# A change to a kernel

A Trainium2 kernel in raw Bass. Each change is traced through the code before it is run; then its result is given, and at the end why.

## The inputs

From the reference program:

~~~python
D_MODEL = 1024
BATCH = 1
SEQ = 1024
DEPTH = 1
GRID_W = 64
CTX_LEN = 256
EPS = 1e-6
ROPE_THETA = 10000.0
Q_BLOCK = 128
BRANCH_WIDTH = D_MODEL // 2
N_BRANCH = 3
DA_HEADS = 4
DA_V_DIM = BRANCH_WIDTH // DA_HEADS
DA_QK_DIM = DA_V_DIM // 2
POOL_WINDOWS = (2, 4, 8, 16)
POOL_GROUPS = 4
POOL_GROUP = BRANCH_WIDTH // POOL_GROUPS
WA_HEAD_DIM = 64
WA_HEADS = BRANCH_WIDTH // WA_HEAD_DIM
WA_KV_HEADS = 2
WA_GROUP = WA_HEADS // WA_KV_HEADS
WA_WINDOW = 128
WA_BLOCK = 128
D_FF = ((8 * D_MODEL + 3 * 256 - 1) // (3 * 256)) * 256
IN_SPLITS = (
    DA_HEADS * 2 * DA_QK_DIM,
    DA_HEADS * 2 * DA_QK_DIM,
    DA_HEADS * DA_V_DIM,
    BRANCH_WIDTH,
    WA_HEADS * WA_HEAD_DIM,
    WA_KV_HEADS * WA_HEAD_DIM,
    WA_KV_HEADS * WA_HEAD_DIM,
    N_BRANCH * D_MODEL,
)
kernel_name = 'hybrid_diffattn_pool_swa_adaln_block'
_drawn_inputs = setup_inputs
def setup_inputs(seed: int = 0) -> dict:
    key = jax.random.key(seed)
    ks = jax.random.split(key, 17)
    def nrm(k, shape, s):
        return jax.random.normal(k, shape, jnp.float32) * s
    return {
        'x': nrm(ks[0], (BATCH, SEQ, D_MODEL), 1.0),
        'c': nrm(ks[1], (BATCH, D_MODEL), 1.0),
        'ctx': nrm(ks[2], (BATCH, CTX_LEN, D_MODEL), 1.0),
        'c_ctx': nrm(ks[3], (D_MODEL,), 1.0),
        'w_ada': nrm(ks[4], (DEPTH, D_MODEL, 6 * D_MODEL), 0.5 * D_MODEL ** -0.5),
        'b_ada': nrm(ks[5], (DEPTH, 6 * D_MODEL), 0.02),
        'norm_g': 1.0 + nrm(ks[6], (DEPTH, 4, D_MODEL), 0.02),
        'w_in': nrm(ks[7], (DEPTH, D_MODEL, IN_WIDTH), D_MODEL ** -0.5),
        'da_lambda': nrm(ks[8], (DEPTH, 4, DA_QK_DIM), 0.1),
        'da_subln_g': 1.0 + nrm(ks[9], (DEPTH, DA_V_DIM), 0.02),
        'pool_w': nrm(ks[10], (DEPTH, POOL_GROUPS, POOL_GROUP, POOL_GROUP), POOL_GROUP ** -0.5),
        'pool_scale': 1.0 + nrm(ks[11], (DEPTH, BRANCH_WIDTH), 0.02),
        'wa_sink': nrm(ks[12], (DEPTH, WA_HEADS), 0.5),
        'w_branch': nrm(ks[13], (DEPTH, N_BRANCH, BRANCH_WIDTH, D_MODEL), BRANCH_WIDTH ** -0.5),
        'w_out': nrm(ks[14], (DEPTH, D_MODEL, D_MODEL), D_MODEL ** -0.5),
        'w_ffn_in': nrm(ks[15], (DEPTH, D_MODEL, 2 * D_FF), D_MODEL ** -0.5),
        'w_ffn_out': nrm(ks[16], (DEPTH, D_FF, D_MODEL), D_FF ** -0.5),
    }
def setup_inputs(seed=0):
    import zlib
    import numpy as np
    out = dict(_drawn_inputs(seed))
    spreads = {}
    factors = {'norm_g': 4.145, 'da_lambda': 5.024, 'da_subln_g': 8.0, 'pool_scale': 8.0, 'wa_sink': 8.0}
    for name, (base, spread) in spreads.items():
        noise = np.random.default_rng([zlib.crc32(name.encode()), seed]).standard_normal(out[name].shape)
        drawn = base * np.exp(spread * noise) if base else spread * noise
        out[name] = jnp.asarray(drawn.astype(out[name].dtype))
    for name, factor in factors.items():
        out[name] = (out[name] * factor).astype(out[name].dtype)
    return out
~~~

## The kernel

This version passes the check below. Parts that the changes do not touch are left out, as marked.

~~~python
import math
from contextlib import ExitStack
import numpy as np
import concourse.bass as bass
from concourse import mybir
F32 = mybir.dt.float32
F32R = mybir.dt.float32r
ALU = mybir.AluOpType
ACT = mybir.ActivationFunctionType
AX = mybir.AxisListType
P = 128
D = 1024
SEQ = 1024
CTX = 256
TOK = SEQ + CTX
KC = D // P
TL = SEQ // P
TT = TOK // P
HALF = 512
NH = SEQ // HALF
GRID_W = 64
# ... lines 22 to 30 left out
BC = BW // P
POOL_WINDOWS = (2, 4, 8, 16)
D_FF = ((8 * D + 3 * 256 - 1) // (3 * 256)) * 256
# ... lines 34 to 37 left out
GW = 3 * P
# ... lines 39 to 44 left out
class Chain:
    def __init__(self, eng, sem, base=0):
        self.eng, self.sem, self.base, self.n = eng, sem, base, 0
    def did(self, ins):
        ins.then_inc(self.sem, 1)
        self.n += 1
    def settle(self):
        self.eng.wait_ge(self.sem, self.base + self.n)
    def link(self, ins):
        self.did(ins)
# ... lines 55 to 68 stand in the diff
        ada_b = sb("ada_b", [P, 48])
        norm_g = sb("norm_g", [P, 4, KC])
        mod = sb("mod", [P, 2 * KC, 2])
        A = sb("A", [P, KC, 2])
        lamv = sb("lamv", [P, 4, HD])
        lamp = sb("lamp", [P, 2, HD])
        lamd = sb("lamd", [P, 4])
# ... lines 76 to 85 stand in the diff
        @block.sync
        def _(sp):
            for dst, src in ((cond, io["cT"]), (ada_b, io["b_adaT"]), (norm_g, io["norm_gT"]), (ident, io["ident"]),
                             (sub_g, io["sub_g"])):
                sp.dma_start(dst[:], src).then_inc(small_in, 16)
            sp.dma_start(lamv[:].rearrange("p a b -> p (a b)"),
                         io["da_lambda"].to_broadcast([P, 4 * HD])).then_inc(small_in, 16)
            xv = io["x"].rearrange("(t p) d -> p t d", p=P)
            cv = io["ctx"].rearrange("(t p) d -> p t d", p=P)
# ... lines 95 to 115 stand in the diff
                    pe.wait_ge(full_ready, u - 3)
                for j, t in enumerate(CH[c]):
                    mm = pe.transpose(banks[u % 4][:, j * P:(j + 1) * P], xt[:, t, k * P:(k + 1) * P], ident[:])
                mm.then_inc(turned, 1)
        @block.scalar
        def _(act):
            act.wait_ge(small_in, 96)
            act.activation(econd[:], cond[:], ACT.Exp, scale=-1.0).then_inc(e_ready, 1)
            act.wait_ge(lam_dots, 1)
            act.activation(lamd[:, 2:4], lamd[:, 0:2], ACT.Exp).then_inc(lam_exp, 1)
            for t in range(TT):
                if t in (0, 4, 8):
                    act.wait_ge(x_in[t // 4], 16)
                if t:
                    act.wait_ge(sq_done, t)
                act.activation(junk[:], xt[:, t, :], ACT.Square, accum_out=ss[:, t:t + 1]).then_inc(sq_done, 1)
                if t == CH[t // 4][-1]:
                    act.wait_ge(mean_ready, t // 4 + 1)
                    act.activation(rs[:, t // 4 * 4:t + 1], ss[:, t // 4 * 4:t + 1], ACT.Sqrt).then_inc(rs_ready, 1)
            act.wait_ge(ab_ready, 2)
# ... lines 136 to 146 stand in the diff
            v.wait_ge(small_in, 96)
            v.wait_ge(e_ready, 1)
            ch.link(v.tensor_scalar(econd[:], econd[:], 1.0, None, ALU.add))
            ch.link(v.reciprocal(econd[:], econd[:]))
            v.tensor_tensor(silu[:].rearrange("p k c -> p c k"), cond[:], econd[:], ALU.mult).then_inc(silu_ready, 1)
            ch.link(v.tensor_tensor(keep["silu_x"][:], cond[:, 0, :], econd[:, 0, :], ALU.mult))
            for i in range(2):
                ins = v.tensor_tensor_reduce(out=lamp[:, i, :], in0=lamv[:, 2 * i, :], in1=lamv[:, 2 * i + 1, :],
                                             scale=1.0, scalar=0.0, op0=ALU.mult, op1=ALU.add,
# ... lines 156 to 158 left out
            ch.did(v.scalar_tensor_tensor(out=neg_lam[:], in0=lamd[:, 3:4], scalar=-LAM_INIT, in1=lamd[:, 2:3],
                                          op0=ALU.add, op1=ALU.subtract))
            ch.link(v.tensor_scalar(sub_g[:], sub_g[:], 1.0 - LAM_INIT, None, ALU.mult))
            for c in range(3):
                a, b = CH[c][0], CH[c][-1] + 1
                v.wait_ge(sq_done, b)
                v.tensor_scalar(ss[:, a:b], ss[:, a:b], 1.0 / D, EPS, ALU.mult, ALU.add).then_inc(mean_ready, 1)
                v.wait_ge(rs_ready, c + 1)
# ... lines 167 to 175 stand in the diff
                                       op0=ALU.add, op1=ALU.mult).then_inc(ab_ready, 1)
# ... lines 177 to 190 stand in the diff
        raw = [sb(f"raw{j}", [P, GW]) for j in range(2)]
        rot = sb("rot", [P, UNITS, HD])
# ... lines 193 to 199 stand in the diff
        st_out, v_out = [sem(f"pj_st_out{j}") for j in range(2)], [sem(f"pj_v_out{j}") for j in range(2)]
        def content(kind, t):
            if kind == "q":
                return 0, 6, False
# ... lines 204 to 207 left out
        LAST = 2
# ... lines 209 to 211 left out
            return (it * 2 + j) * (TT // 2) + t // 2
        CR = 2
        block = ctx.enter_context(nc.Block())
        @block.sync
# ... lines 216 to 223 stand in the diff
                        sp.wait_ge(w_lo_ready, (it * 2 + j + 1) * KC)
                        sp.dma_start(w_raw[j][:], io["w_tok"][it * 2 + j + 2]).then_inc(w_in[j], 16)
                    for t in range(tiles(kind)):
                        col, units, has_v = content(kind, t)
                        skip = 4 - units if kind == "kv" else 0
                        if has_v:
                            sp.wait_ge(raw_ready, item(it, j, t) + 1 + 4)
                            sp.dma_start(io["vals"][it * 2 + j, t], raw[t % 2][:, 2 * P:GW]).then_inc(v_out[t % 2], 16)
# ... lines 232 to 234 left out
            with sp.Fori(0, LAST) as it:
                turn(it, LOOP_KINDS, lambda j: io["stacks_da"][it * 2 + j], True)
            turn(LAST, LAST_KINDS, lambda j: io["stacks_wa"][4 * j:4 * j + 4 + 2 * j], False)
            for s in range(2):
                sp.wait_ge(st_out[s], 16 * (uses(LAST, 1, TL) + 1))
                sp.wait_ge(v_out[s], 16 * (uses(LAST, 1, 0) + 1))
        @block.tensor
        def _(pe):
            def accumulate(it, j, t, kind):
                col, units, has_v = content(kind, t)
# ... lines 245 to 250 stand in the diff
            def turn_units(it, j, t, kind):
                col, units, has_v = content(kind, t)
                pe.wait_ge(cut_ready, item(it, j, t) + 1 + CR)
                pe.wait_ge(st_ready, item(it, j, t) + 1)
                for u in range(units):
                    mm = pe.transpose(banks[4 + 2 * (t % 2) + u // 4][:, (u % 4) * P:(u % 4 + 1) * P],
                                      cut[t % 2][:, u, :, :].rearrange("p a d -> p (a d)").bitcast(F32), ident[:])
                mm.then_inc(turned, 1)
# ... lines 259 to 266 stand in the diff
                        turn_units(it, jj, tt, kk)
                turn_units(it, j, t, kind)
            pe.sem_inc(turned, CR)
            with pe.Fori(0, LAST) as it:
                turn(it, LOOP_KINDS)
            turn(LAST, LAST_KINDS)
        @block.scalar
        def _(act):
            def weight_hi(group, slot, k, landed):
                act.wait_ge(w_in[slot], landed)
                act.activation(w_hi[slot][:, k, :], w_raw[slot][:, k, :], ACT.Copy).then_inc(w_hi_ready, 1)
            def copy_units(it, j, t, kind):
                col, units, has_v = content(kind, t)
                act.wait_ge(turned, item(it, j, t) + 1 + CR)
# ... lines 281 to 288 left out
            def turn(it, kinds, more):
                todo = [(j, t, kind) for j, kind in enumerate(kinds) for t in range(tiles(kind))]
                for i, (j, t, kind) in enumerate(todo):
# ... lines 292 to 295 left out
                    act.activation(raw[t % 2][:, col:GW], banks[(2 * j + t) % 4][:, col:GW], ACT.Copy).then_inc(raw_ready, 1)
# ... lines 297 to 305 left out
                act.sem_inc(st_out[s], 16)
                act.sem_inc(v_out[s], 16)
            for k in range(KC):
                weight_hi(0, 0, k, 16)
# ... lines 310 to 325 stand in the diff
                col, units, has_v = content(kind, t)
                src, c = raw[t % 2], cut[t % 2]
                v.wait_ge(raw_ready, item(it, j, t) + 1 + 4)
                v.wait_ge(turned, item(it, j, t) + 1)
                x = src[:, col:col + units * HD].rearrange("p (u d) -> p u d", d=HD)
                if t < TL:
# ... lines 332 to 334 left out
                    ch.did(v.tensor_tensor(rot[:, 0:units, :], x, cs, ALU.mult))
                    ch.did(v.tensor_tensor(swp[:, 0:units, 0:HD:2], x[:, :, 1:HD:2], sn[:, :, 0:HD:2], ALU.mult))
                    ch.link(v.tensor_tensor(swp[:, 0:units, 1:HD:2], x[:, :, 0:HD:2], sn[:, :, 1:HD:2], ALU.mult))
                    x = rot[:, 0:units, :]
                    ch.link(v.tensor_tensor(x, x, swp[:, 0:units, :], ALU.add))
                ch.did(v.tensor_copy(c[:, 0:units, 0, :], x))
                ch.settle()
                v.tensor_tensor(c[:, 0:units, 1, :], x, c[:, 0:units, 0, :].bitcast(F32), ALU.subtract)\
# ... lines 343 to 348 stand in the diff
                for j, kind in enumerate(kinds):
                    for t in range(tiles(kind)):
                        cut_tile(ch, it, j, t, kind)
                return ch.n
            with v.Fori(0, LAST) as it:
                assert turn(it, LOOP_KINDS) == OWN
            turn(LAST, LAST_KINDS)
# ... lines 356 to 361 left out
        mm = pe.matmul(out, sl, mh, start=False, stop=last)
    return mm
def features(nc, sem, banks, io, keep):
    h_hi, h_lo, psum = keep["h_hi"], keep["h_lo"], keep["psum"]
# ... lines 366 to 371 left out
    PIECES = 4 * D // AC
    A_TURNS = PIECES // 4
    with ExitStack() as ctx:
        sb = lambda n, s, d=F32: ctx.enter_context(nc.sbuf_tensor(n, s, d))
        w_raw = [sb(f"f_raw{j}", [P, KC, P]) for j in range(2)]
        w_hi = [sb(f"f_hi{j}", [P, KC, P], F32R) for j in range(2)]
        w_lo = [sb(f"f_lo{j}", [P, KC, P], F32R) for j in range(2)]
        gst = [sb(f"gst{j}", [P, HALF]) for j in range(2)]
# ... lines 380 to 393 left out
        w_in, piece_in = [sem(f"ft_w_in{j}") for j in range(2)], [sem(f"ft_piece_in{j}") for j in range(2)]
        w_hi_ready, w_lo_ready, acc_done, taken = sem("ft_w_hi"), sem("ft_w_lo"), sem("ft_acc"), sem("ft_taken")
# ... lines 396 to 401 left out
        block = ctx.enter_context(nc.Block())
        @block.sync
        def _(sp):
            for j in range(2):
                sp.dma_start(w_raw[j][:], io["w_feat"][j]).then_inc(w_in[j], 16)
            for dst, src in ((pw, io["pool_w"]), (pscale, io["pool_scaleT"]), (badaT, io["b_adaT"]), (ngT, io["norm_gT"])):
                sp.dma_start(dst[:], src).then_inc(small_in, 16)
            def load_w(f, slot):
                sp.wait_ge(w_lo_ready, f - 1)
                sp.dma_start(w_raw[slot][:], io["w_feat"][f]).then_inc(w_in[slot], 16)
            def load_piece(q, slot):
                sp.wait_ge(piece_used, q + 1)
                sp.dma_start(piece[slot][:], io["w_ada"].rearrange("(k p) n -> p k n", p=P)
                             .rearrange("p k (a n) -> a p k n", n=AC)[2 * D // AC + q]).then_inc(piece_in[slot], 16)
            def store_gate(f):
                for n in range(NH):
                    sp.wait_ge(gst_ready, (f - G) * NH + n + 1)
                    sp.dma_start(gates[f - G][:, n * HALF:(n + 1) * HALF], gst[n][:]).then_inc(gst_out[n], 16)
# ... lines 420 to 445 left out
            for i in range(2):
                if i:
                    sp.wait_ge(row_used, 1)
                sp.dma_start(brow[:], io["b_ada"][0:1, (2 + 3 * i) * D:(3 + 3 * i) * D].to_broadcast([P, D])).then_inc(row_in, 16)
                sp.dma_start(grow[:], io["norm_g"][1 + 2 * i:2 + 2 * i, :].to_broadcast([P, D])).then_inc(row_in, 16)
# ... lines 451 to 456 left out
        def _(pe):
            def tile(f, slot):
                pe.wait_ge(w_lo_ready, f + 1)
# ... lines 460 to 496 left out
        def _(act):
            def weight_hi(f, slot, landed):
                act.wait_ge(w_in[slot], landed)
                act.wait_ge(acc_done, f + 1)
                act.activation(w_hi[slot][:], w_raw[slot][:], ACT.Copy).then_inc(w_hi_ready, 1)
# ... lines 502 to 536 left out
        def _(pool):
            with pool.Fori(0, TILES // 2) as it:
                for j in range(2):
                    pool.wait_ge(w_hi_ready, it * 2 + j + 1)
                    nc.gpsimd.tensor_tensor(w_lo[j][:], w_raw[j][:], w_hi[j][:].bitcast(F32),
                                            ALU.subtract).then_inc(w_lo_ready, 1)
        @block.vector
        def _(v):
# ... lines 545 to 551 left out
            v.tensor_tensor(pw_lo[:], pw[:], pw_hi[:].bitcast(F32), ALU.subtract).then_inc(pw_ready, 1)
            for g, w in enumerate(POOL_WINDOWS):
# ... lines 554 to 569 left out
                v.tensor_tensor(pl_lo[:], other[:, 0:SEQ], pl_hi[:].bitcast(F32), ALU.subtract).then_inc(pooled, 1)
# ... lines 571 to 575 left out
            with v.Fori(0, A_TURNS) as it:
                own = Chain(v, dve, it * (4 * (KC - 1)) + n0)
                for q in range(4):
# ... lines 579 to 581 left out
                    for k in range(1, KC):
                        ins = v.scalar_tensor_tensor(out=out, in0=piece[q % 2][:, k, :], scalar=silu_x[:, k:k + 1], in1=out,
# ... lines 584 to 600 left out
def diff(nc, sem, banks, io, keep):
    psum, ident, neg_lam, o, ss = keep["psum"], keep["ident"], keep["neg_lam"], keep["o"], keep["o_ss"]
# ... lines 603 to 605 left out
    with ExitStack() as ctx:
        sb = lambda n, s, d=F32: ctx.enter_context(nc.sbuf_tensor(n, s, d))
# ... lines 608 to 623 left out
        turned, free = ([sem(f"da_{n}{b}") for b in range(2)] for n in ("turned", "free"))
# ... lines 625 to 628 left out
        def slot(it, i, what):
            n = 3 * (i - LAG_TURN) + RING.index(what)
            return n % 2, it * USES + n // 2
        block = ctx.enter_context(nc.Block())
        @block.sync
        def _(sp):
            def load_head(h):
                j = h % 2
                src = io["stacks_da"][h]
                for dst, s in ((q_st[j][:], src[0:2, :, 0:SEQ]), (k_st[j][:], src[2:4])):
                    sp.dma_start(dst.bitcast(F32), s.rearrange("s p n -> p s n")).then_inc(head_in[j], 16)
                for a0, b0 in ((0, HD), (HD, 0)):
                    sp.dma_start(k_sw[j][a0:a0 + HD].bitcast(F32),
                                 src[2:4, b0:b0 + HD].rearrange("s p n -> p s n")).then_inc(head_in[j], 16)
                sp.dma_start(val[j][:], io["vals"][h].rearrange("t p n -> p t n")).then_inc(head_in[j], 16)
            load_head(0)
            load_head(1)
            for j in range(2):
                sp.wait_ge(av_done, TL * (j + 1))
                load_head(2 + j)
# ... lines 649 to 784 left out
def window(nc, sem, banks, io, keep):
    psum, ident, y_hi, y_lo = keep["psum"], keep["ident"], keep["y_hi"], keep["y_lo"]
    o_da, ss, sub_g = keep["o"], keep["o_ss"], keep["sub_g"]
    UN = 2 * TL
# ... lines 789 to 791 left out
    with ExitStack() as ctx:
        sb = lambda n, s, d=F32: ctx.enter_context(nc.sbuf_tensor(n, s, d))
# ... lines 794 to 811 left out
        turned, free = ([sem(f"wa_{n}{b}") for b in range(4)] for n in ("turned", "free"))
# ... lines 813 to 830 left out
        def slot(kv, what, u, part=0):
            n = ring[what, u, part]
            return n % 4, kv * PER_BANK + n // 4
        block = ctx.enter_context(nc.Block())
# ... lines 835 to 932 left out
        def _(act):
# ... lines 934 to 963 left out
            for g in range(GROUPS):
                act.wait_ge(da_turned, g + 1)
                act.activation(y_hi[0][:, g // NH, g % NH * HALF:(g % NH + 1) * HALF], banks[g % 4], ACT.Copy,
                               scale=sub_g[:, 0:1]).then_inc(ya_hi_ready, 1)
# ... lines 968 to 982 left out
        def _(pool):
            for n in range(BC):
                pool.wait_ge(yb_hi_ready, n + 1)
                nc.gpsimd.tensor_tensor(y_lo[1][:, n, :], y_in[n % 2][:], y_hi[1][:, n, :].bitcast(F32),
                                        ALU.subtract).then_inc(yb_lo_ready, 1)
# ... lines 988 to 1074 left out
def merge(nc, sem, banks, io, keep):
    y_hi, y_lo, m = keep["y_hi"], keep["y_lo"], keep["m"]
    psum = keep["psum"]
    WN = 3 * BC * P
    with ExitStack() as ctx:
        sb = lambda n, s, d=F32: ctx.enter_context(nc.sbuf_tensor(n, s, d))
        w_raw = [sb(f"b_raw{j}", [P, 3, BC, P]) for j in range(2)]
        w_hi = [sb(f"b_hi{j}", [P, 3, BC, P], F32R) for j in range(2)]
        w_lo = [sb(f"b_lo{j}", [P, 3, BC, P], F32R) for j in range(2)]
        g = [sb(f"b_g{j}", [P, 3, SEQ]) for j in range(2)]
        tmp = sb("b_tmp", [P, SEQ])
        w_in, g_in = [sem(f"mg_w_in{j}") for j in range(2)], [sem(f"mg_g_in{j}") for j in range(2)]
        w_hi_ready, w_lo_ready, acc_done, m_ready, taken, dve = (sem(f"mg_{n}") for n in
# ... lines 1088 to 1090 left out
        block = ctx.enter_context(nc.Block())
        @block.sync
        def _(sp):
            def load(i, j):
                sp.dma_start(w_raw[j][:], io["w_br"][i]).then_inc(w_in[j], 16)
                sp.dma_start(g[j][:], gates[i]).then_inc(g_in[j], 16)
            load(0, 0)
            load(1, 1)
            with sp.Fori(0, TURNS - 1) as it:
                for j in range(2):
                    sp.wait_ge(w_lo_ready, it * 2 + j + 1)
                    sp.wait_ge(m_ready, it * 2 + j + 1)
                    load(it * 2 + j + 2, j)
        @block.tensor
        def _(pe):
            def tile(t, j, phase):
                pe.wait_ge(w_lo_ready, t + 1)
                for i in range(3):
                    r = (3 * phase + i) % 4
                    pe.wait_ge(taken, t * 3 + i + 1)
                    for k in range(BC):
                        mm = wide_product(pe, [banks[2 * r + n] for n in range(NH)],
                                          (w_hi[j][:, i, k, :], w_lo[j][:, i, k, :]),
                                          [(y_hi[i][:, k, n * HALF:(n + 1) * HALF], y_lo[i][:, k, n * HALF:(n + 1) * HALF])
                                           for n in range(NH)], k == 0, k == BC - 1)
                    mm.then_inc(acc_done, 1)
            with pe.Fori(0, TURNS // 2) as it:
                for q in range(4):
                    tile(it * 4 + q, q % 2, q)
        @block.scalar
        def _(act):
            with act.Fori(0, TURNS) as it:
                for j in range(2):
                    act.wait_ge(w_in[j], it * 16 + 16)
                    act.wait_ge(acc_done, (it * 2 + j) * 3 + 1)
                    act.activation(w_hi[j][:], w_raw[j][:], ACT.Copy).then_inc(w_hi_ready, 1)
        @block.gpsimd
        def _(pool):
            with pool.Fori(0, TURNS) as it:
                for j in range(2):
                    pool.wait_ge(w_hi_ready, it * 2 + j + 1)
                    nc.gpsimd.tensor_tensor(w_lo[j][:], w_raw[j][:], w_hi[j][:].bitcast(F32),
                                            ALU.subtract).then_inc(w_lo_ready, 1)
        @block.vector
        def _(v):
# ... lines 1136 to 1138 left out
            with v.Fori(0, TURNS // 2) as it:
                ch = Chain(v, dve, it * OWN)
                for q in range(4):
# ... lines 1142 to 1144 left out
                    for i in range(3):
                        r = (3 * q + i) % 4
                        v.wait_ge(acc_done, t * 3 + i + 8)
                        ins = v.tensor_tensor(out if i == 0 else tmp[:], psum[:, 2 * r * HALF:2 * (r + 1) * HALF],
# ... lines 1149 to 1157 left out
def residual(nc, sem, banks, io, keep):
    psum, ident, m, h_hi, h_lo = keep["psum"], keep["ident"], keep["m"], keep["h2_hi"], keep["h2_lo"]
    A2, B2, row = keep["A2"], keep["B2"], keep["gate_row"][0]
    with ExitStack() as ctx:
        sb = lambda n, s, d=F32: ctx.enter_context(nc.sbuf_tensor(n, s, d))
        w_raw = [sb(f"o_raw{j}", [P, D]) for j in range(2)]
        w_hi, w_lo = sb("o_hi", [P, KC, D], F32R), sb("o_lo", [P, KC, D], F32R)
# ... lines 1165 to 1167 left out
        full = sb("o_full", [P, KC, P])
        ss, rs = sb("o_ss", [P, 2, 2]), sb("o_rs", [P, 2, 2])
        w_in, x_in, x_out = ([sem(f"rs_{n}{j}") for j in range(2)] for n in ("w_in", "x_in", "x_out"))
        w_hi_ready, w_lo_ready, m_hi_ready, m_lo_ready = (sem(f"rs_{n}") for n in ("w_hi", "w_lo", "m_hi", "m_lo"))
        acc_done, ss_ready, mean_ready, root_ready, taken = (sem(f"rs_{n}") for n in ("acc", "ss", "mean", "root", "taken"))
        x_ready, xn_ready, turned, full_ready, h_ready, dve = (sem(f"rs_{n}") for n in ("x", "xn", "turned", "full", "h", "dve"))
        block = ctx.enter_context(nc.Block())
        @block.sync
        def _(sp):
            for k in range(KC):
                if k >= 2:
                    sp.wait_ge(w_lo_ready, k - 1)
                sp.dma_start(w_raw[k % 2][:], io["w_out"][k * P:(k + 1) * P, :]).then_inc(w_in[k % 2], 16)
            for t in range(TL):
                if t >= 2:
                    sp.wait_ge(x_out[t % 2], 16 * (t // 2))
                    sp.wait_ge(xn_ready, t - 1)
                sp.dma_start(x[t % 2][:], io["x"][t * P:(t + 1) * P, :]).then_inc(x_in[t % 2], 16)
                if t:
                    sp.wait_ge(x_ready, t)
                    sp.dma_start(io["x_mid"][t - 1], x[(t - 1) % 2][:]).then_inc(x_out[(t - 1) % 2], 16)
            sp.wait_ge(x_ready, TL)
            sp.dma_start(io["x_mid"][TL - 1], x[(TL - 1) % 2][:]).then_inc(x_out[(TL - 1) % 2], 16)
            for j in range(2):
                sp.wait_ge(x_out[j], 16 * TL // 2)
# ... lines 1193 to 1250 left out
        def _(pool):
            def cut_m(t):
                pool.wait_ge(m_hi_ready, t + 1)
                nc.gpsimd.tensor_tensor(m_lo[t % 2][:], m[:, :, t * P:(t + 1) * P], m_hi[t % 2][:].bitcast(F32),
                                        ALU.subtract).then_inc(m_lo_ready, 1)
            for t in range(TL):
                cut_m(t)
        @block.vector
        def _(v):
# ... lines 1260 to 1263 left out
            for t in range(TL):
# ... lines 1265 to 1285 left out
                v.tensor_tensor(h_lo[at], full[:], h_hi[at].bitcast(F32), ALU.subtract).then_inc(h_ready, 1)
def ffn_in(nc, sem, banks, io, keep):
    psum, h_hi, h_lo, f = keep["psum"], keep["h2_hi"], keep["h2_lo"], keep["f"]
    DEPTH = 4
    TURNS = 2 * FC // DEPTH
    with ExitStack() as ctx:
        sb = lambda n, s, d=F32: ctx.enter_context(nc.sbuf_tensor(n, s, d))
        w_raw = [sb(f"i_raw{j}", [P, KC, P]) for j in range(2)]
        w_hi = [sb(f"i_hi{j}", [P, KC, P], F32R) for j in range(2)]
        w_lo = [sb(f"i_lo{j}", [P, KC, P], F32R) for j in range(2)]
        act_g = [sb(f"i_act{j}", [P, HALF]) for j in range(2)]
        w_in = [sem(f"fi_w_in{j}") for j in range(2)]
        w_hi_ready, w_lo_ready, acc_done, silu_ready, f_ready = (sem(f"fi_{n}") for n in ("w_hi", "w_lo", "acc", "silu", "f"))
        w_ff = io["w_ff"]
        block = ctx.enter_context(nc.Block())
        @block.sync
        def _(sp):
            for j in range(2):
                sp.dma_start(w_raw[j][:], w_ff[0, j]).then_inc(w_in[j], 16)
            with sp.Fori(1, FC) as m:
                for j in range(2):
                    sp.wait_ge(w_lo_ready, m * 2 + j - 1)
                    sp.dma_start(w_raw[j][:], w_ff[m, j]).then_inc(w_in[j], 16)
        @block.tensor
        def _(pe):
            with pe.Fori(0, TURNS) as it:
                for b in range(DEPTH):
                    pe.wait_ge(w_lo_ready, it * DEPTH + b + 1)
                    if b % 2 == 0:
                        pe.wait_ge(f_ready, it * DEPTH + b + 1)
                    for k in range(KC):
                        mm = wide_product(pe, [banks[2 * b + n] for n in range(NH)],
                                          (w_hi[b % 2][:, k, :], w_lo[b % 2][:, k, :]),
                                          [(h_hi[:, k, n * HALF:(n + 1) * HALF], h_lo[:, k, n * HALF:(n + 1) * HALF])
                                           for n in range(NH)], k == 0, k == KC - 1)
                    mm.then_inc(acc_done, 1)
        @block.scalar
        def _(act):
            def weight_hi(b, slot, landed):
                act.wait_ge(w_in[slot], landed)
                act.wait_ge(acc_done, b + 1)
                act.activation(w_hi[slot][:], w_raw[slot][:], ACT.Copy).then_inc(w_hi_ready, 1)
            def silu(it, b):
                act.wait_ge(acc_done, it * DEPTH + b + 3)
                for n in range(NH):
                    act.wait_ge(f_ready, it * DEPTH + b + n + 3)
                    act.activation(act_g[n][:], banks[2 * b + n], ACT.Silu).then_inc(silu_ready, 1)
            def turn(it, more):
                for b in range(DEPTH):
                    if b % 2 == 0:
                        silu(it, b)
                    if b < 2 or more:
                        weight_hi(it * DEPTH + b + 2, b % 2, (it * 2 + b // 2 + 1) * 16 + 16)
            weight_hi(0, 0, 16)
            weight_hi(1, 1, 16)
            with act.Fori(0, TURNS - 1) as it:
                turn(it, True)
            turn(TURNS - 1, False)
        @block.gpsimd
        def _(pool):
            with pool.Fori(0, FC) as m:
                for j in range(2):
                    pool.wait_ge(w_hi_ready, m * 2 + j + 1)
                    nc.gpsimd.tensor_tensor(w_lo[j][:], w_raw[j][:], w_hi[j][:].bitcast(F32),
                                            ALU.subtract).then_inc(w_lo_ready, 1)
        @block.vector
        def _(v):
            v.sem_inc(f_ready, 4)
            v.sem_inc(acc_done, 2)
            with v.Fori(0, TURNS) as it:
                for b in range(1, DEPTH, 2):
                    v.wait_ge(acc_done, it * DEPTH + b + 3)
                    for n in range(NH):
                        v.wait_ge(silu_ready, it * DEPTH + b + n)
                        v.tensor_tensor(f[:, it * 2 + b // 2, n * HALF:(n + 1) * HALF], banks[2 * b + n], act_g[n][:],
                                        ALU.mult).then_inc(f_ready, 1)
def ffn_out(nc, sem, banks, io, keep):
    psum, f, row = keep["psum"], keep["f"], keep["gate_row"][1]
    T = 4
    with ExitStack() as ctx:
        sb = lambda n, s, d=F32: ctx.enter_context(nc.sbuf_tensor(n, s, d))
        w_raw = [sb(f"u_raw{j}", [P, D]) for j in range(2)]
        w_hi, w_lo = ([sb(f"u_{n}{j}", [P, D], F32R) for j in range(2)] for n in ("hi", "lo"))
# ... lines 1369 to 1373 left out
        w_in, x_in = [sem(f"fo_w_in{j}") for j in range(2)], sem("fo_x_in")
        w_hi_ready, w_lo_ready, f_hi_ready, f_lo_ready, acc_k, acc_done = (
            sem(f"fo_{n}") for n in ("w_hi", "w_lo", "f_hi", "f_lo", "acc_k", "acc"))
# ... lines 1377 to 1379 left out
        block = ctx.enter_context(nc.Block())
        @block.sync
        def _(sp):
            w_out = io["w_ffn_out"].rearrange("(k p) n -> k p n", p=P)
            def load_x(c):
                for t in range(T):
                    sp.dma_start(x[t][:], io["x_mid"][c * T + t]).then_inc(x_in, 16)
            load_x(0)
            for j in range(2):
                sp.dma_start(w_raw[j][:], w_out[j]).then_inc(w_in[j], 16)
            for c in range(NH):
                with sp.Fori(0, FC // 2 - 1) as it:
                    for j in range(2):
                        sp.wait_ge(w_lo_ready, it * 2 + (j + c * FC + 1))
                        sp.dma_start(w_raw[j][:], w_out[it * 2 + j + 2]).then_inc(w_in[j], 16)
                if c + 1 < NH:
                    for j in range(2):
                        sp.wait_ge(w_lo_ready, c * FC + FC - 1 + j)
                        sp.dma_start(w_raw[j][:], w_out[j]).then_inc(w_in[j], 16)
# ... lines 1399 to 1405 left out
        def _(pe):
            def chunk(step, j, first, last):
                pe.wait_ge(w_lo_ready, step + 1)
# ... lines 1409 to 1430 left out
        def _(act):
            def cut(step, c, k, j, landed):
                act.wait_ge(w_in[j], landed)
# ... lines 1434 to 1436 left out
                act.activation(w_hi[j][:], w_raw[j][:], ACT.Copy).then_inc(w_hi_ready, 1)
                act.activation(f_hi[j][:], f[:, k, c * HALF:(c + 1) * HALF], ACT.Copy).then_inc(f_hi_ready, 1)
            def copy_out(c):
                for t in range(T):
# ... lines 1441 to 1443 left out
                    act.activation(y[t][:], psum[:, 2 * t * HALF:2 * (t + 1) * HALF], ACT.Copy).then_inc(y_copied, 1)
# ... lines 1445 to 1467 left out
        def _(pool):
            for c in range(NH):
                with pool.Fori(0, FC // 2) as it:
                    for j in range(2):
                        pool.wait_ge(f_hi_ready, it * 2 + (c * FC + j + 1))
                        nc.gpsimd.tensor_tensor(f_lo[j][:], f[:, it * 2 + j, c * HALF:(c + 1) * HALF], f_hi[j][:].bitcast(F32),
                                                ALU.subtract).then_inc(f_lo_ready, 1)
        @block.vector
        def _(v):
            def weight_lo(step, j):
                v.wait_ge(w_hi_ready, step + 1)
                v.tensor_tensor(w_lo[j][:], w_raw[j][:], w_hi[j][:].bitcast(F32), ALU.subtract).then_inc(w_lo_ready, 1)
            ch = Chain(v, dve)
            for k in range(2):
                weight_lo(k, k)
            for c in range(NH):
                with v.Fori(1, FC // 2) as it:
                    for j in range(2):
                        weight_lo(it * 2 + (c * FC + j), j)
                if c + 1 < NH:
                    for k in range(2):
                        weight_lo((c + 1) * FC + k, k)
                v.wait_ge(ss_ready, T * (c + 1))
                v.tensor_scalar(ss[:], ss[:], 1.0 / D, EPS, ALU.mult, ALU.add).then_inc(mean_ready, 1)
                v.wait_ge(root_ready, c + 1)
                ch.link(v.reciprocal(ss[:], ss[:]))
                v.wait_ge(x_in, 16 * T * (c + 1))
                for t in range(T):
                    ch.link(v.scalar_tensor_tensor(out=y[t][:], in0=y[t][:], scalar=ss[:, t:t + 1], in1=row[:], op0=ALU.mult,
                                                   op1=ALU.mult))
                    v.tensor_tensor(y[t][:], y[t][:], x[t][:], ALU.add).then_inc(out_ready, 1)
def tables():
    f = np.float32
    rows = SEQ // GRID_W
    row = np.repeat(np.arange(rows, dtype=f), GRID_W)
# ... lines 1503 to 1518 left out
def lay_out(x, c, ctx, c_ctx, w_ada, b_ada, norm_g, w_in, da_lambda, da_subln_g, pool_w, pool_scale, wa_sink,
            w_branch, w_out, w_ffn_in, w_ffn_out):
    a = lambda v: np.ascontiguousarray(v)
    w = np.asarray(w_in)[0]
# ... lines 1523 to 1525 left out
    groups += [[(qw0 + 6 * HD, P), (kw0, P), (vw0, P)], [(qw0, GW)]]
    chunks = lambda m: m.reshape(m.shape[0] // P, P, -1).transpose(1, 0, 2)
    w_tok = a(np.stack([chunks(np.concatenate([w[:, s:s + n] for s, n in g], axis=1)) for g in groups]))
# ... lines 1529 to 1533 left out
    return {
# ... lines 1535 to 1537 left out
        "w_tok": w_tok, "w_feat": w_feat, "da_lambda": a(np.asarray(da_lambda)[0].reshape(1, -1)),
# ... lines 1539 to 1542 left out
SCRATCH = {"stacks_da": [DA_HEADS, 4, P, TOK], "stacks_wa": [10, P, TOK], "vals": [DA_HEADS + 1, TT, P, P],
           "gates": [3, KC, P, SEQ], "yb": [BC, P, SEQ], "x_mid": [TL, P, D]}
def program(nc, io, upto=99):
    with ExitStack() as ctx:
        taken = []
        def sem(name):
            taken.append(nc.alloc_semaphore(name=name))
            return taken[-1]
        tensor = lambda stack, n, s, d=F32, side="left": stack.enter_context(nc.sbuf_tensor(n, s, d, side=side))
        psum = ctx.enter_context(nc.psum_tensor("psum", [P, 8 * HALF], F32))
        banks = [psum[:, i * HALF:(i + 1) * HALF] for i in range(8)]
        keep = {"psum": psum, "silu_x": tensor(ctx, "silu_x", [P, KC]), "ident": tensor(ctx, "ident", [P, P]),
                "neg_lam": tensor(ctx, "neg_lam", [P, 1]), "sub_g": tensor(ctx, "sub_g_sb", [P, 1]),
                "gate_row": [tensor(ctx, f"gate_row{i}", [P, D]) for i in range(2)],
                "A2": tensor(ctx, "A2", [P, KC]), "B2": tensor(ctx, "B2", [P, KC])}
# ... lines 1558 to 1566 stand in the diff
            return
        o_stack = ctx.enter_context(ExitStack())
        keep["o"] = tensor(o_stack, "o", [P, DA_HEADS * TL, P], F32, "right")
        keep["o_ss"] = tensor(o_stack, "o_squares", [P, DA_HEADS * TL], F32, "right")
        diff(nc, sem, banks, io, keep)
        if upto < 5:
# ... lines 1573 to 1575 left out
        with ExitStack() as ys, ExitStack() as ms:
# ... lines 1577 to 1580 left out
            keep["m"] = tensor(ms, "m", [P, KC, SEQ], F32, "right")
            if upto >= 6:
                merge(nc, sem, banks, io, keep)
            ys.close()
            with ExitStack() as h2:
                keep["h2_hi"] = tensor(h2, "h2_hi", [P, KC, SEQ], F32R)
                keep["h2_lo"] = tensor(h2, "h2_lo", [P, KC, SEQ], F32R)
                if upto >= 7:
                    residual(nc, sem, banks, io, keep)
                ms.close()
                keep["f"] = tensor(ctx, "f", [P, FC, SEQ], F32, "right")
                if upto >= 8:
                    ffn_in(nc, sem, banks, io, keep)
        if upto >= 9:
# ... lines 1595 to 1601 left out
    io = {k: nc.dram_tensor(f"in_{k}", a.shape, mybir.dt.from_np(a.dtype), kind="ExternalInput").ap()
          for k, a in laid.items()}
    for k, shape in SCRATCH.items():
        io[k] = nc.dram_tensor(f"{k}_dram", shape, F32, kind="Internal").ap()
# ... lines 1606 to 1609 left out
~~~

## The check

Each version is built for the chip and then run in the instruction-level simulator with its race detector on. The run must end, and the outputs must be finite and agree with the reference within bounds. A version can fail by a data race, a semaphore race, a deadlock, NaN or inf, wrong values, a read of memory that it has not written, or a refusal by the build. The simulator fills memory that was never written with NaN and refuses most reads of bytes that still belong to an earlier tile.

## Change 1, to the kernel above

~~~diff
--- before.py
+++ after.py
@@ -55,14 +55,17 @@
         self.settle()
 def prepare(nc, sem, banks, io, keep):
     h_hi, h_lo, ident, neg_lam, sub_g = keep["h_hi"], keep["h_lo"], keep["ident"], keep["neg_lam"], keep["sub_g"]
-    ADA = 4
+    AW = 256
+    ADA, BUFS = 2 * D // AW, 4
     UN = [(c, k) for c in range(3) for k in range(KC)]
     with ExitStack() as ctx:
         sb = lambda n, s, d=F32: ctx.enter_context(nc.sbuf_tensor(n, s, d))
         xt = sb("xt", [P, TT, D])
-        ada = [sb(f"ada{j}", [P, KC, HALF]) for j in range(ADA)]
+        ada = [sb(f"ada{j}", [P, KC, AW]) for j in range(BUFS)]
         junk = sb("junk", [P, D])
-        full = sb("full", [P, 2, HALF])
+        full = sb("full", [P, 4, HALF])
+        row = sb("ada_row", [2, 2 * D])
+        rows = keep["psum"][0:2, 4 * HALF:8 * HALF]
         cond = sb("cond", [P, 2, KC])
         econd = sb("econd", [P, 2, KC])
         silu = sb("silu", [P, KC, 2])
@@ -76,10 +79,12 @@
         ss = sb("ss", [P, TT])
         rs = sb("rs", [P, TT])
         small_in, x_in = sem("pr_small_in"), [sem(f"pr_x_in{j}") for j in range(3)]
-        ada_in = [sem(f"pr_ada_in{j}") for j in range(ADA)]
-        e_ready, silu_ready, ada_done, ab_ready = sem("pr_e"), sem("pr_silu"), sem("pr_ada_done"), sem("pr_ab")
+        ada_in = [sem(f"pr_ada_in{j}") for j in range(BUFS)]
+        e_ready, silu_ready, ada_used, ab_ready = sem("pr_e"), sem("pr_silu"), sem("pr_ada_used"), sem("pr_ab")
+        row_ready, ada_turned = sem("pr_row"), sem("pr_ada_turned")
         sq_done, mean_ready, rs_ready, xn_ready = sem("pr_sq"), sem("pr_mean"), sem("pr_rs"), sem("pr_xn")
-        turned, full_ready, h_ready, dve, act_own = sem("pr_turned"), sem("pr_full"), sem("pr_h"), sem("pr_dve"), sem("pr_act")
+        turned, full_ready, hi_ready, dve = sem("pr_turned"), sem("pr_full"), sem("pr_hi"), sem("pr_dve")
+        lo_ready = [sem(f"pr_lo{j}") for j in range(2)]
         lam_dots, lam_exp = sem("pr_lam_dots"), sem("pr_lam_exp")
         CH = [range(0, 4), range(4, 8), range(8, 10)]
         block = ctx.enter_context(nc.Block())
@@ -95,21 +100,27 @@
             av = io["w_ada"].rearrange("(k p) n -> p k n", p=P)
             sp.dma_start(xt[:, 0:4, :], xv[:, 0:4, :]).then_inc(x_in[0], 16)
             for j in range(ADA):
-                sp.dma_start(ada[j][:], av[:, :, j * HALF:(j + 1) * HALF]).then_inc(ada_in[j], 16)
-                if j == 1:
+                if j >= BUFS:
+                    sp.wait_ge(ada_used, j - BUFS + 1)
+                sp.dma_start(ada[j % BUFS][:], av[:, :, j * AW:(j + 1) * AW]).then_inc(ada_in[j % BUFS], 16)
+                if j == ADA - 3:
                     sp.dma_start(xt[:, 4:8, :], xv[:, 4:8, :]).then_inc(x_in[1], 16)
-                    sp.dma_start(xt[:, 8:10, :], cv).then_inc(x_in[2], 16)
+            sp.dma_start(xt[:, 8:10, :], cv).then_inc(x_in[2], 16)
+            for j in range(2):
+                sp.dma_start(keep["w_raw"][j][:], io["w_tok"][j]).then_inc(keep["w_in"][j], 16)
         @block.tensor
         def _(pe):
             pe.wait_ge(silu_ready, 1)
             for j in range(ADA):
-                pe.wait_ge(ada_in[j], 16)
-                for b in range(4):
-                    n = 4 * j + b
-                    for k in range(KC):
-                        mm = pe.matmul(banks[7][:, 2 * n:2 * n + 2], ada[j][:, k, b * P:(b + 1) * P], silu[:, k, :],
-                                       start=(k == 0), stop=(k == KC - 1))
-            mm.then_inc(ada_done, 1)
+                pe.wait_ge(ada_in[j % BUFS], 16 * (j // BUFS + 1))
+                for k in range(KC):
+                    mm = pe.matmul(rows[:, j * AW:(j + 1) * AW], silu[:, k, :], ada[j % BUFS][:, k, :], start=(k == 0),
+                                   stop=(k == KC - 1))
+                mm.then_inc(ada_used, 1)
+            pe.wait_ge(row_ready, ADA)
+            for n in range(2 * KC):
+                mm = pe.transpose(banks[4][:, 2 * n:2 * n + 2], row[:, n * P:(n + 1) * P], ident[0:2, 0:2])
+            mm.then_inc(ada_turned, 1)
             for u, (c, k) in enumerate(UN):
                 pe.wait_ge(xn_ready, [4, 8, 10][c])
                 if u >= 4:
@@ -136,11 +147,21 @@
             for u, (c, k) in enumerate(UN):
                 w = len(CH[c]) * P
                 act.wait_ge(turned, u + 1)
-                if u >= 2:
-                    act.wait_ge(h_ready, u - 1)
+                if u >= 4:
+                    act.wait_ge(lo_ready[u % 2], u // 2 - 1)
                 i = 1 if c == 2 else 0
-                act.activation(full[:, u % 2, 0:w], banks[u % 4][:, 0:w], ACT.Identity, scale=A[:, k, i:i + 1],
+                act.activation(full[:, u % 4, 0:w], banks[u % 4][:, 0:w], ACT.Identity, scale=A[:, k, i:i + 1],
                                bias=mod[:, k, i:i + 1]).then_inc(full_ready, 1)
+        def low_part(eng, u, c, k):
+            w, t0 = len(CH[c]) * P, CH[c][0] * P
+            eng.wait_ge(hi_ready, u + 1)
+            eng.tensor_tensor(h_lo[:, k, t0:t0 + w], full[:, u % 4, 0:w], h_hi[:, k, t0:t0 + w].bitcast(F32),
+                              ALU.subtract).then_inc(lo_ready[u % 2], 1)
+        @block.gpsimd
+        def _(pool):
+            for u, (c, k) in enumerate(UN):
+                if u % 2:
+                    low_part(pool, u, c, k)
         @block.vector
         def _(v):
             ch = Chain(v, dve)
@@ -167,9 +188,12 @@
                 ch.link(v.reciprocal(rs[:, a:b], rs[:, a:b]))
                 for t in CH[c]:
                     v.tensor_scalar(xt[:, t, :], xt[:, t, :], rs[:, t:t + 1], None, ALU.mult).then_inc(xn_ready, 1)
-            v.wait_ge(ada_done, 1)
+            for j in range(ADA):
+                v.wait_ge(ada_used, j + 1)
+                v.tensor_copy(row[:, j * AW:(j + 1) * AW], rows[:, j * AW:(j + 1) * AW]).then_inc(row_ready, 1)
+            v.wait_ge(ada_turned, 1)
             for i in range(2):
-                ch.did(v.tensor_tensor(mod[:, :, i], banks[7][:, i:4 * KC:2], ada_b[:, 0:2 * KC], ALU.add))
+                ch.did(v.tensor_tensor(mod[:, :, i], banks[4][:, i:4 * KC:2], ada_b[:, 0:2 * KC], ALU.add))
             ch.settle()
             for i in range(2):
                 v.scalar_tensor_tensor(out=A[:, :, i], in0=mod[:, KC:2 * KC, i], scalar=1.0, in1=norm_g[:, 0, :],
@@ -177,14 +201,14 @@
             for u, (c, k) in enumerate(UN):
                 w, t0 = len(CH[c]) * P, CH[c][0] * P
                 v.wait_ge(full_ready, u + 1)
-                ch.link(v.tensor_copy(h_hi[:, k, t0:t0 + w], full[:, u % 2, 0:w]))
-                v.tensor_tensor(h_lo[:, k, t0:t0 + w], full[:, u % 2, 0:w], h_hi[:, k, t0:t0 + w].bitcast(F32),
-                                ALU.subtract).then_inc(h_ready, 1)
+                v.tensor_copy(h_hi[:, k, t0:t0 + w], full[:, u % 4, 0:w]).then_inc(hi_ready, 1)
+                if u % 2 == 0:
+                    low_part(v, u, c, k)
 def project(nc, sem, banks, io, keep):
     h_hi, h_lo, ident = keep["h_hi"], keep["h_lo"], keep["ident"]
     with ExitStack() as ctx:
         sb = lambda n, s, d=F32: ctx.enter_context(nc.sbuf_tensor(n, s, d))
-        w_raw = [sb(f"w_raw{j}", [P, KC, GW]) for j in range(2)]
+        w_raw, w_in = keep["w_raw"], keep["w_in"]
         w_hi = [sb(f"w_hi{j}", [P, KC, GW], F32R) for j in range(2)]
         w_lo = [sb(f"w_lo{j}", [P, KC, GW], F32R) for j in range(2)]
         cosT, sinT = sb("cosT", [P, TL, HD]), sb("sinT", [P, TL, HD])
@@ -193,7 +217,7 @@
         swp = sb("swp", [P, UNITS, HD])
         cut = [sb(f"cut{j}", [P, UNITS, 2, HD], F32R) for j in range(2)]
         st = [sb(f"st{j}", [P, UNITS, P], F32R) for j in range(2)]
-        table_in, w_in = sem("pj_table_in"), [sem(f"pj_w_in{j}") for j in range(2)]
+        table_in = sem("pj_table_in")
         w_hi_ready, w_lo_ready = sem("pj_w_hi"), sem("pj_w_lo")
         acc_done, raw_ready, cut_ready = sem("pj_acc"), sem("pj_raw"), sem("pj_cut")
         turned, st_ready, dve = sem("pj_turned"), sem("pj_st"), sem("pj_dve")
@@ -216,8 +240,6 @@
         def _(sp):
             sp.dma_start(cosT[:], io["cosT"]).then_inc(table_in, 16)
             sp.dma_start(sinT[:], io["sinT"]).then_inc(table_in, 16)
-            for j in range(2):
-                sp.dma_start(w_raw[j][:], io["w_tok"][j]).then_inc(w_in[j], 16)
             def turn(it, kinds, stacks, more):
                 for j, kind in enumerate(kinds):
                     if more:
@@ -245,6 +267,8 @@
                 bank = banks[(2 * j + t) % 4]
                 pe.wait_ge(raw_ready, item(it, j, t) + 1)
                 for k in range(KC):
+                    if t == 0:
+                        pe.wait_ge(w_lo_ready, it * 2 * KC + (j * KC + k + 1))
                     mm = parts_product(pe, bank[:, col:GW], (h_hi[:, k, t * P:(t + 1) * P], h_lo[:, k, t * P:(t + 1) * P]),
                                        (w_hi[j][:, k, col:GW], w_lo[j][:, k, col:GW]), k == 0, k == KC - 1)
                 mm.then_inc(acc_done, 1)
@@ -259,8 +283,6 @@
             def turn(it, kinds):
                 todo = [(j, t, kind) for j, kind in enumerate(kinds) for t in range(tiles(kind))]
                 for i, (j, t, kind) in enumerate(todo):
-                    if t == 0:
-                        pe.wait_ge(w_lo_ready, (it * 2 + j + 1) * KC)
                     accumulate(it, j, t, kind)
                     if i:
                         jj, tt, kk = todo[i - 1]
@@ -310,16 +332,18 @@
             with act.Fori(0, LAST) as it:
                 turn(it, LOOP_KINDS, True)
             turn(LAST, LAST_KINDS, False)
+        def weight_lo(eng, group, slot):
+            for k in range(KC):
+                eng.wait_ge(w_hi_ready, group * KC + k + 1)
+                eng.tensor_tensor(w_lo[slot][:, k, :], w_raw[slot][:, k, :], w_hi[slot][:, k, :].bitcast(F32),
+                                  ALU.subtract).then_inc(w_lo_ready, 1)
         @block.gpsimd
         def _(pool):
-            def weight_lo(group, slot):
-                for k in range(KC):
-                    pool.wait_ge(w_hi_ready, group * KC + k + 1)
-                    nc.gpsimd.tensor_tensor(w_lo[slot][:, k, :], w_raw[slot][:, k, :], w_hi[slot][:, k, :].bitcast(F32),
-                                            ALU.subtract).then_inc(w_lo_ready, 1)
-            with pool.Fori(0, LAST + 1) as it:
+            pool.wait_ge(w_lo_ready, KC)
+            weight_lo(pool, 1, 1)
+            with pool.Fori(1, LAST + 1) as it:
                 for j in range(2):
-                    weight_lo(it * 2 + j, j)
+                    weight_lo(pool, it * 2 + j, j)
         @block.vector
         def _(v):
             def cut_tile(ch, it, j, t, kind):
@@ -343,6 +367,7 @@
                  .then_inc(cut_ready, 1)
             OWN = 2 * (5 * TL + (TT - TL))
             v.sem_inc(cut_ready, CR)
+            weight_lo(v, 0, 0)
             v.wait_ge(table_in, 32)
             def turn(it, kinds):
                 ch = Chain(v, dve, it * OWN)
@@ -1558,9 +1583,12 @@
         with ExitStack() as first:
             keep["h_hi"] = tensor(first, "h_hi", [P, KC, TOK], F32R)
             keep["h_lo"] = tensor(first, "h_lo", [P, KC, TOK], F32R)
-            prepare(nc, sem, banks, io, keep)
-            if upto >= 2:
-                project(nc, sem, banks, io, keep)
+            with ExitStack() as pj:
+                keep["w_raw"] = [tensor(pj, f"w_raw{j}", [P, KC, GW], F32, "right") for j in range(2)]
+                keep["w_in"] = [sem(f"pj_w_in{j}") for j in range(2)]
+                prepare(nc, sem, banks, io, keep)
+                if upto >= 2:
+                    project(nc, sem, banks, io, keep)
             if upto >= 3:
                 features(nc, sem, banks, io, keep)
         if upto < 4:
~~~

### Trace

1. Hunks in order.
 - Sizes: `AW = 256`, `ADA, BUFS = 8, 4`; `ada` becomes four [P, 8, 256] tiles, `full` four slots; new `row` [2, 2048], and `rows` = PSUM banks 4 to 7, partitions 0 and 1.
 - Semaphores: `ada_used`, `row_ready`, `ada_turned`, `hi_ready` and `lo_ready[2]` replace `ada_done`, `h_ready` and `act_own`.
 - Sync: the ada loads reuse buffers, the xt loads move, and the first `w_raw` loads move into `prepare`.
 - Tensor: silu is the stationary operand; eight row groups, then 16 transposes into bank 4.
 - Scalar: `full[:, u % 4]`, gated on `lo_ready`. GpSimd does the odd low parts.
 - Vector: eight PSUM row copies, `mod` from bank 4, even low parts only.
 - `project`: `w_raw` and `w_in` come from `keep`; PE waits per k on `w_lo_ready`; Vector cuts group 0, Pool cuts group 1 onward.
 - `program`: `pj` stack, with `w_raw` on the right side.

2. Space in `prepare`, bytes per partition. Kept: silu_x 32, ident 512, neg_lam 4, sub_g 4, gate rows 8192, A2 32, B2 32 = 8808. h_hi and h_lo: 81920. w_raw: 2 × 8 × 384 × 4 = 24576. xt 40960, ada 32768, junk 4096, full 8192, row 8192 = 94208. cond, econd, silu 192; ada_b 192; norm_g 128; mod 128; A 64; lamv 1024 and lamp 512 (head size 64); lamd 16; ss and rs 80 = 2336. Total 211848. The Trainium skill's SBUF page gives 224 − 16, about 208 KiB. The slack is about 1,000 bytes; rounding neg_lam, sub_g, lamd, ss and rs to 32 bytes adds about 120. It fits, though narrowly. In `project`, w_raw only changes sides.

3. The ada ring. `sp.wait_ge(ada_used, j - BUFS + 1)`: j=4 waits for 1 (group 0 has read slot 0), j=7 waits for 4 (group 3 has read slot 3). PE waits `16 * (j // BUFS + 1)`: 16 for j=0..3, 32 for j=4..7. Each semaphore has one load in flight, since the reload follows consumption. PE needs only silu and these loads, so sync cannot stall for ever; x_in[1] is issued after j=5 and x_in[2] after j=7. Vector's norms need those, and PE needs Vector again only at `pe.wait_ge(row_ready, ADA)`. No cycle.

4. Row matmul shapes. Stationary `silu[:, k, :]` is [128, 2], moving is [128, 256], output is [2, 256]: half a bank, never crossing one (j=0,1 in bank 4; j=6,7 in bank 7). j=1's start clears written bits in bank 4 after group 0 has finished; data stays, and nothing accumulates on group 0 again. Values are sound.

5. Does a Vector copy meet a PE write in one bank? After `v.wait_ge(ada_used, j + 1)`, Vector reads `rows[:, j*AW:(j+1)*AW]`. For j=0, PE could by this wait alone be writing j=1 into the other half of bank 4. Vector reaches the copies only after the chunk 2 norms, hence after x_in[2], which sync issues after its wait for `ada_used` 4. Groups 0 to 3 are therefore finished before the first copy.

6. The remaining pairs are not so covered. Copy 4 needs `ada_used` 5; group 5 also writes bank 6, quadrant 0. Copy 6 and group 7 share bank 7. No semaphore orders these. The bytes are disjoint, so no byte is raced on, but the Trainium skill's PSUM page says disjoint columns of one bank and quadrant still collide when accessed at once. In time, ada 7 is queued ahead of the ctx rows; after those land, two squares, mean, Sqrt, reciprocal and two scalings precede copy 0. Group 7 is eight 256-column matmuls, likely done before copy 4. The exposure is real as ordering, but unlikely as an actual overlap.

7. Transposes. `row` is fully written by eight copies, and `row_ready` 8 also shows that the copies have finished reading bank 4 before PE overwrites it. Input [2, 128] with `ident[0:2, 0:2]` gives [128, 2] at columns 2n, 2n+1. n=15 ends at column 31, and `i:4 * KC:2` takes 16 values per condition. That matches `mod` [P, 16, 2]. `ada_turned` closes the read. The later unit transposes use banks 0 to 3.

8. The full ring. u=4 waits `lo_ready[0]` ≥ 1 (unit 0), u=5 waits `lo_ready[1]` ≥ 1 (unit 1), u=12 waits 5 (units 0,2,4,6,8), u=23 waits 10 (odd units through 19). Each is exactly unit u−4. Each low part follows `eng.wait_ge(hi_ready, u + 1)`, so the high copy has also finished with that slot. Each `lo_ready` has a single incrementing engine. Pool's operands are all SBUF; its output columns are separate from Vector's. Closed.

9. The moved weight loads. `w_raw` is on the right side, overlapping nothing live in `prepare`. Each `w_in` gets 16 there, and Scalar's `act.wait_ge(w_in[slot], landed)` with 16 still guards the first read. The removed loads are not duplicated.

10. `w_lo_ready` now has two writers. Could Pool's increments satisfy a wait meant for Vector's? `pool.wait_ge(w_lo_ready, KC)` holds Pool until all eight Vector increments are in; Pool then takes group 1, and its loop 1..2 covers groups 2 to 5. Sync's reload wait of 8 for slot 0 is thus met only by Vector. Vector's wait on `w_hi_ready` 1..8 is fed by Scalar's unconditional first loop. No cycle.

11. PE's per-k wait: group 0 waits 1..8, group 1 waits 9..16, it=2 j=1 waits 41..48. Each kind begins at t=0, so every group is covered, and later tiles follow on the same engine. Slot reuse of `w_hi` lies in Scalar lines that are left out; Pool's later writes still follow `w_hi_ready` as they did.

12. Weighing. Values, ring counts and semaphores close; the space sum closes with about 1 KiB to spare. The riskiest access is the Vector copy of row group 4 or 6 beside PE's group 5 or 7 in the same bank. Its bytes are disjoint, and the late ctx load probably keeps them apart in time, but no wait closes it at bank granularity. The forecast is a pass, with a PSUM bank conflict as the main alternative.

Verdict before the run: it passes the check (chance of passing: 60 in 100).

### Result

The version failed with a data race.

~~~text
PsumBankConflict: PSUM bank conflict (core 0): DVE READ(psum) and the earlier PE WRITE(psum) both use PSUM bank 6, partitions 0-31, and nothing orders them: the earlier instruction is PE instruction #48 and engine DVE is only synchronized with PE instructions through #40.
Prior Instruction I-131 :  PE Matmult out=[dt.float32@psum_set+3328:[[4096, 2], [1, 256]]] in=[dt.float32@ada1_set+1792:[[2048, 128], [1, 256]], dt.float32@silu_set+14:[[16, 128], [1, 2]]] start_tensor_calc=False stop_tensor_calc=True tile_size=(128, 32) tile_position=(0, 0)  update:S[pr_ada_used]++1
Current Instruction I-471 : DVE TensorCopy wait:S[pr_ada_used]>=5 out=[dt.float32@ada_row_set+1024:[[2048, 2], [1, 256]]] in=[dt.float32@psum_set+3072:[[4096, 2], [1, 256]]]  update:S[pr_row]++1
~~~

## Trying a fix

Step 6 of the trace found this pair. Wait `S[pr_ada_used]>=5` belongs to copy 4, reading bank 6 from `psum_set+3072`; PE instruction #48 ends group 5, writing at `+3328`. Eight matmuls per group make #40 group 4's last. Copy 6 with group 7 repeats it.

~~~diff
--- before.py
+++ after.py
@@ -190,5 +190,5 @@
                     v.tensor_scalar(xt[:, t, :], xt[:, t, :], rs[:, t:t + 1], None, ALU.mult).then_inc(xn_ready, 1)
             for j in range(ADA):
-                v.wait_ge(ada_used, j + 1)
+                v.wait_ge(ada_used, j // 2 * 2 + 2)
                 v.tensor_copy(row[:, j * AW:(j + 1) * AW], rows[:, j * AW:(j + 1) * AW]).then_inc(row_ready, 1)
             v.wait_ge(ada_turned, 1)
~~~

The waits become 2, 2, 4, 4, 6, 6, 8, 8, so both groups of a bank are finished before either copy reads it, in bank 7 as in bank 6. PE asks nothing of Vector before `row_ready`, so no cycle forms, and no counts or tiles change. The remaining risk is a fault behind this one, in the transposes, the split low parts or the left-out lines of `project`. Chance of passing: 86 in 100.

The patched version passed the check.

The pass bears out that waits of 2, 2, 4, 4, 6, 6, 8, 8 order the copies; on a chip it was not run. The patch cures the fault and gives up only a copy beside a write in the same bank. The forecast's "PE asks nothing of Vector before `row_ready`" is false: `pe.wait_ge(silu_ready, 1)` comes first. Vector signals it before its copies, so there is still no cycle.

## Why change 1 failed

The rule that decides is that two engines may not use one bank and quadrant unordered, even on disjoint bytes; it is stated by the message and by the Trainium skill's PSUM page. Before the change, Vector's one `v.wait_ge(ada_done, 1)` followed the last matmul into bank 7. On a chip an actual overlap raises `PSUM_COLLISION` and colliding reads mostly return wrong data, though late timing may often keep the pair apart (not run).

The trace in hindsight. Step 6 found the pair, "group 5 also writes bank 6", then dismissed it as "unlikely as an actual overlap". It let estimated timing stand for order, though the check fails a version by a data race. Step 12 carried that into the forecast while admitting "no wait closes it at bank granularity". The printed wait `j + 1` against two groups per bank, with sync's last wait for `ada_used` at only 4, was enough to decide it.

Step 5 holds for copy 0: the x_in[2] load is queued after sync's wait for 4. The same order also covers copy 2, whose neighbour is group 3, which agrees with the message naming bank 6 first. The pair in bank 7 is the same fault; the patched version waits for 8 there, so it is gone too.

To carry over. When PSUM output is split into pieces smaller than a bank and another engine drains them piece by piece, check that every TensorE write to that bank and quadrant is ordered either before or after each drain; disjoint columns and expected timing do not order them.
